# A change to a kernel

A Trainium2 kernel in raw Bass. Each change is traced through the code before it is run; then its result is given, and at the end why.

## The inputs

From the reference program:

~~~python
D_MODEL = 1024
BATCH = 1
SEQ = 256
DEPTH = 2
GRID_W = 64
CTX_LEN = 256
HEAD_DIM = 64
BLOCK = 128
WINDOW = 128
ROPE_BASE = 10000.0
NORM_EPS = 1e-6
NEG_INF = -1e30
N_BRANCH = 4
BRANCH_WIDTH = 256
RW_HEADS = 4
RW_WIDTH = RW_HEADS * HEAD_DIM
RW_DECAY_LORA = 64
RW_AAA_LORA = 64
RW_MV_LORA = 32
RW_GATE_LORA = 128
RW_GN_EPS = 64e-5
SW_HEADS = 4
SW_KV_HEADS = 2
MLA_HEADS = 4
MLA_NOPE = 64
MLA_ROPE = 32
MLA_V = 64
MLA_Q_RANK = 256
MLA_KV_RANK = 128
GA_HEADS = 4
GA_KV_HEADS = 2
D_FF = 3584
N_EXPERTS = 8
TOP_K = 2
D_FF_EXPERT = 3584
MOE_BLOCK = 128
IN_WIDTHS = (4 * RW_WIDTH,
             SW_HEADS * HEAD_DIM, SW_KV_HEADS * HEAD_DIM, SW_KV_HEADS * HEAD_DIM,
             MLA_Q_RANK, MLA_KV_RANK, MLA_ROPE,
             GA_HEADS * HEAD_DIM, GA_KV_HEADS * HEAD_DIM, GA_KV_HEADS * HEAD_DIM,
             N_BRANCH * D_MODEL)
kernel_name = 'hybrid_flow_backbone'
~~~

The reference program's inputs, by name, type and shape:

~~~text
x: float32 [1, 256, 1024]
c: float32 [1, 1024]
ctx: float32 [1, 256, 1024]
c_ctx: float32 [1024]
w_mod: float32 [2, 1024, 6144]
b_mod: float32 [2, 6144]
norm1: float32 [2, 1024]
norm2: float32 [2, 1024]
w_in: float32 [2, 1024, 6560]
w_branch: float32 [2, 4, 256, 1024]
w_out: float32 [2, 1024, 1024]
rw_mu: float32 [2, 2, 1024]
rw_w0: float32 [2, 2, 256]
rw_w1: float32 [2, 2, 256, 64]
rw_w2: float32 [2, 2, 64, 256]
rw_a0: float32 [2, 2, 256]
rw_a1: float32 [2, 2, 256, 64]
rw_a2: float32 [2, 2, 64, 256]
rw_v0: float32 [1, 256]
rw_v1: float32 [1, 256, 32]
rw_v2: float32 [1, 32, 256]
rw_g1: float32 [2, 256, 128]
rw_g2: float32 [2, 128, 256]
rw_k_k: float32 [2, 256]
rw_k_a: float32 [2, 256]
rw_r_k: float32 [2, 256]
rw_ln_w: float32 [2, 256]
rw_ln_b: float32 [2, 256]
sw_sink: float32 [2, 4]
mla_q_norm: float32 [2, 256]
mla_w_uq: float32 [2, 256, 384]
mla_kv_norm: float32 [2, 128]
mla_w_ukv: float32 [2, 128, 512]
ga_q_norm: float32 [2, 64]
ga_k_norm: float32 [2, 64]
ffn_w1: float32 [1, 1024, 3584]
ffn_w3: float32 [1, 1024, 3584]
ffn_w2: float32 [1, 3584, 1024]
moe_router: float32 [1, 1024, 8]
moe_w1: float32 [1, 8, 1024, 3584]
moe_w3: float32 [1, 8, 1024, 3584]
moe_w2: float32 [1, 8, 3584, 1024]
final_norm: float32 [1024]
~~~

## The kernel

This version passes the check below. Parts that the changes do not touch are left out, as marked.

~~~python
import numpy as np
import concourse.bass as bass
from concourse import mybir
from contextlib import ExitStack
P = 128
D = 1024
KD = D // P
CTX = 256
LAT = 256
TOK = CTX + LAT
DEPTH = 2
UW = 2048
UC = UW // KD
RING = 4
MOE_RING = 7
HALF = UW // 2
CH = 128
NCH = TOK // CH
HD = 64
EXPERTS = 8
FF = 3584
FT = FF // P
# ... lines 23 to 28 stand in the diff
I32 = mybir.dt.int32
F32R = mybir.dt.float32r
VEC = {}
_n = 0
for _name, _w in (("c", 8), ("cc", 8), ("b_mod", 96), ("norm1", 16), ("norm2", 16), ("final", 8), ("mu", 32),
                  ("w0", 8), ("a0", 8), ("v0", 2), ("k_k", 4), ("k_a", 4), ("r_k", 4), ("ln_w", 4), ("ln_b", 4),
                  ("mla_q", 4), ("mla_kv", 2), ("ga_q", 2), ("ga_k", 2), ("sink", 8), ("eps", 1), ("eps_kk", 1),
# ... lines 36 to 56 left out
MIXER_UNITS = PROJ_UNITS + MERGE_UNITS + OUT_UNITS
FFN_IN_UNITS, FFN_OUT_UNITS = 2 * PAIRS, FT // 2
DENSE_UNITS = 2 * MOD_UNITS + 2 * MIXER_UNITS + FFN_IN_UNITS + FFN_OUT_UNITS
LAYER_UNITS = ([MOD_UNITS + u for u in range(MIXER_UNITS + FFN_IN_UNITS + FFN_OUT_UNITS)],
               [DENSE_UNITS - MIXER_UNITS + u for u in range(MIXER_UNITS)])
HALVES = [(u, b) for units in LAYER_UNITS for u in units for b in range(2)]
LAYER_END = (2 * len(LAYER_UNITS[0]), len(HALVES))
LAYER_START = (0, LAYER_END[0])
ATT_AT, GATE_AT = 8, 2 * PROJ_UNITS
OUT_AT = GATE_AT + 2 * MERGE_UNITS
# ... lines 67 to 73 stand in the diff
TH_, AH_, GH_, VH_ = 16, 17, 18, 19
LW_, Q_, A_, KDIR_ = 20, 22, 24, 26
HATS_ = 28
Y_, VT_ = 18, 14
# ... lines 78 to 80 left out
QC, KC, VC, PB, PTB, SB = 20, 24, 28, 30, 34, 36
# ... lines 82 to 89 left out
        rows, cols = key
# ... lines 91 to 94 left out
    def tick(self, sem, *step):
        self.count[sem.name] = self.count.get(sem.name, 0) + 1
        self.marks[step] = (sem.name, self.count[sem.name])
        return sem, 1
# ... lines 99 to 104 left out
def backbone(nc, wstream, small, vecs, consts, router, xin, out, known):
    book = Book(known)
    ALU, ACT, AX = mybir.AluOpType, mybir.ActivationFunctionType, mybir.AxisListType
    ctx = ExitStack()
    with ctx:
        def sb(name, shape, dt=F32):
            return ctx.enter_context(nc.sbuf_tensor(name, shape, dt))
        def sem(name):
            return ctx.enter_context(nc.semaphore(name))
# ... lines 114 to 131 left out
        half = sb("half", [P, 2, 2, NCH])
# ... lines 133 to 138 left out
        mx = sb("mx", [P, 4])
        nm = sb("nm", [P, 4])
        dn = sb("dn", [P, 4])
        es = sb("es", [P, 4])
        rs = sb("rs", [P, 4])
        bank = [ctx.enter_context(nc.psum_tensor(f"bank{i}", [P, TOK], F32)) for i in range(8)]
        unit_loaded = [sem(f"unit_loaded{i}") for i in range(RING)]
        moe_loaded = [sem(f"moe_loaded{i}") for i in range(MOE_RING)]
# ... lines 147 to 149 left out
        products = sem("products")
# ... lines 151 to 153 left out
        tick = book.tick
        by_name = {s.name: s for s in (unit_used, products, vectors, scalars, pooled)}
        def done(*step):
            name, value = book.known.get(step, ("products", 1))
            return by_name[name], value
        def T(i, n=1):
            return arena[:, i, :] if n == 1 else arena[:, i:i + n, :]
        def V(name, i=0, n=1):
            return vec[:, VEC[name] + i:VEC[name] + i + n]
        def C(name, n=128, at=0):
            return cn[:, CN[name] + at:CN[name] + at + n]
        def S(name, at=0, n=128):
# ... lines 166 to 176 left out
        def X(d, i, j):
# ... lines 178 to 212 left out
        def attention_products(l):
            q, a = slice(lo(l), TOK), slice(0, TOK)
            return [(SWQ, P, q, "features"), (SWQ + 1, P, q, "features"),
# ... lines 216 to 219 left out
                    (GAK, P, a, "features"), (GAV, P, a, "tokens")]
        router_w = sb("router_w", [P, KD, EXPERTS])
        logit, pick1, pick2 = sb("logit", [P, 2, 8]), sb("pick1", [P, 2, 8]), sb("pick2", [P, 2, 8])
        scan8, gate8, rank8 = sb("scan8", [P, 2, 8]), sb("gate8", [P, 2, 8]), sb("rank8", [P, 2, 8])
# ... lines 224 to 231 stand in the diff
            return nc.alloc_sbuf_tensor_at(name, shape, F32R, offset=at)
        def tile_at(i):
            return arena_at + 4 * TOK * i
        wh = part("weights_high", [P, 4, HALF], high_at)
        ring_low = part("weights_low", [P, RING, UW], ring_at)
        more = T(25, 12).rearrange("p a b -> p (a b)").rearrange("p (s w) -> p s w", s=MOE_RING - RING)
# ... lines 238 to 241 left out
        h_parts = {"rwkv": (split_tiles("h_high_rwkv", 16), split_tiles("h_low_rwkv", 24)),
                   "attention": (split_tiles("h_high_attention", 28), split_tiles("h_low_attention", 36)),
                   "gates": (split_tiles("h_high_gates", 8), h_low),
                   "ffn": (split_tiles("h_high_ffn", 30), h_low)}
        y_high = (split_tiles("y_high0", 16, 4), split_tiles("y_high1", 40, 4))
        y_low = split_tiles("y_low", 0)
        m_high, m_low = split_tiles("m_high", 8), split_tiles("m_low", MT)
        hid_high, hid_low = split_tiles("hid_high", 38, 4), split_tiles("hid_low", 0, FT)
# ... lines 250 to 255 stand in the diff
        xh = part("tokens_high", [P, KD, SLOTS], tile_at(8))
        xl = part("tokens_low", [P, KD, SLOTS], tile_at(10))
        gh = part("hidden_high", [P, FT, SLOTS], tile_at(14))
        gl = part("hidden_low", [P, FT, SLOTS], hT_at)
        gact = T(12).rearrange("p (a f) -> p a f", a=2)
        ghid = T(13).rearrange("p (a f) -> p a f", a=2)
        ys = T(21, 2).rearrange("p a b -> p (a b)")
        pm = T(23).rearrange("p (g t s) -> p g t s", g=2, t=2)
        ptg = T(24)[:, 0:LAT]
        e_products, e_scalars, e_vectors = sem("e_products"), sem("e_scalars"), sem("e_vectors")
        moe_used = sem("moe_used")
# ... lines 267 to 269 left out
        def in_pass(i, *step):
            name, value = book.known.get(step, ("e_products", 1))
            s = by_name[name]
            return s, (i + 1) * per_pass(s) + value
        block = ctx.enter_context(nc.Block())
        @block.sync
        def _(sp):
            sp.dma_start(vec[:], vecs).then_inc(vec_loaded, 16)
            sp.dma_start(ring[:, 0, :], wstream[0]).then_inc(unit_loaded[0], 16)
            sp.dma_start(xT[:], xin).then_inc(x_loaded, 16)
            for u in range(1, RING):
                sp.dma_start(ring[:, u, :], wstream[u]).then_inc(unit_loaded[u], 16)
            scratch = {units[0] + u: l for l, units in enumerate(LAYER_UNITS) for u in (5, 6, 7)}
            assert all(u % RING for u in scratch)
            for u in range(RING, DENSE_UNITS):
                sp.wait_ge(unit_used, u - RING + 1)
                if u in scratch:
                    sp.wait_ge(*done("hats", scratch[u], 1, 1))
                sp.dma_start(ring[:, u % RING, :], wstream[u]).then_inc(unit_loaded[u % RING], 16)
            for s in range(MOE_RING):
                if s < RING:
                    sp.wait_ge(unit_used, DENSE_UNITS - (DENSE_UNITS - 1 - s) % RING)
                else:
                    sp.wait_ge(*done("root", ("n2", 1)))
                sp.dma_start(moe_slot(s)[0], wstream[DENSE_UNITS + s]).then_inc(moe_loaded[s], 16)
            with sp.Fori(1, EXPERTS * MOE_UNITS // MOE_RING) as i:
                for s in range(MOE_RING):
                    sp.wait_ge(moe_used, MOE_RING * i + (MOE_UNITS + s - MOE_RING + 1))
# ... lines 298 to 311 stand in the diff
        @block.tensor
        def _(pe):
            def mod_unit(l, m):
                u = m if l == 0 else LAYER_UNITS[1][0] - MOD_UNITS + m
                pe.wait_ge(unit_loaded[u % RING], 16 * (u // RING + 1))
                return ring[:, u % RING, :]
            def mm(o, lhsT, rhs, first=True, last=True):
                return nc.tensor.matmul(o, lhsT, rhs, start=first, stop=last)
            def three(o, left, right, first, last):
                mm(o, left[0], right[0], first, False)
                mm(o, left[0], right[1], False, False)
                return mm(o, left[1], right[0], False, last)
            half = [0]
            def next_half():
# ... lines 326 to 328 left out
                pe.wait_ge(*done("weights low", j))
# ... lines 330 to 334 left out
            def project(o, w, stage, l, cols, width=P):
                high, low = h_parts[stage]
                for k in range(KD):
                    pe.wait_ge(*done("h low", stage, l, k))
                    left = (w[0][:, k * P:k * P + width], w[1][:, k * P:k * P + width])
# ... lines 340 to 371 left out
            def low_rank(l):
# ... lines 373 to 387 left out
                for j in range(2):
                    pe.wait_ge(*done("kk square", l, j))
                    mm(bank[j][:], C("heads"), T(TMP_ + j)).then_inc(*tick(products, "kk sum", l, j))
# ... lines 391 to 572 left out
            def attention_in(l):
                outs = attention_products(l)
                for n, (dst, width, cols, kind) in enumerate(outs):
# ... lines 576 to 584 left out
                    else:
                        high, low = h_parts["attention"]
# ... lines 587 to 628 left out
            def attention(l):
                units = heads_of(l)
                for n in range(len(units) + 3):
                    if n < len(units):
# ... lines 633 to 641 left out
                        if br == 1:
                            left, right = T(QC + h)[0:96, q:q + P], T(KC + h)[0:96, 0:nk]
                        else:
                            tq, tk = ((SWQ, SWK), None, (GAQ, GAK))[br]
                            half_rows = slice(HD * (h // 2), HD * (h // 2) + HD)
                            left, right = T(tq + h % 2)[half_rows, q:q + P], T(tk)[half_rows, 0:nk]
# ... lines 648 to 672 left out
            def merge(l):
                cols = slice(lo(l), TOK)
                last = len(heads_of(l)) - 1
# ... lines 676 to 700 left out
                for t in range(KD):
# ... lines 702 to 706 left out
                    for k in range(KD):
                        at = slice(k * P, (k + 1) * P)
                        pe.wait_ge(*done("m low", l, k))
# ... lines 710 to 712 left out
            def dense_ffn(l):
                for p in range(PAIRS):
                    for part_ in range(2):
                        for c in range(2):
                            t = 2 * p + c
                            j, *w = next_half()
                            if t >= 4:
                                pe.wait_ge(*done("silu" if part_ == 0 else "hidden", l, t - 4))
                            ins = project(bank[4 * part_ + t % 4][:], w, "ffn", l, slice(0, TOK))
                            half_done(ins, j, "w1" if part_ == 0 else "w3", l, t)
                for k in range(FT):
                    j, *w = next_half()
                    pe.wait_ge(*done("hidden low", l, k))
                    for t in range(KD):
                        at = slice(t * P, (t + 1) * P)
                        if k == 0:
                            pe.wait_ge(*(done("silu", l, FT - 4 + t) if t < 4 else done("hidden", l, FT - 8 + t)))
# ... lines 730 to 765 left out
            for i in range(4):
                for k in range(4):
                    ins = nc.tensor.transpose(bank[2 + i][:, k * P:(k + 1) * P],
                                              hT[:, i % 2 * 4 + k, CTX + i // 2 * P:CTX + (i // 2 + 1) * P], C("ident"))
                ins.then_inc(*tick(products, "tokens turned", i))
            pe.wait_ge(*done("picks"))
            mm(bank[6][:, 0:8], C("tri"), pick1[:, 0, :])
            mm(bank[6][:, 8:16], C("ones"), pick1[:, 0, :], True, False)
# ... lines 774 to 856 stand in the diff
            again = pe.value_load(over_i[0:1, 0:1], min_val=0, max_val=3)
            with pe.If(again > 0):
# ... lines 859 to 864 stand in the diff
            act.dma_start(cn[:], consts).then_inc(const_loaded, 16)
            act.dma_start(sm[:], small[0]).then_inc(small_loaded, 16)
            act.dma_start(router_w[:], router).then_inc(router_loaded, 16)
            def f(o, i, func, **kw):
                return nc.scalar.activation(o, i, func, **kw)
            def own():
                act.wait_ge(scalars, book.reached(scalars))
            def root(o, i, scale, eps, *step):
                f(o, i, ACT.Sqrt, scale=scale, bias=eps).then_inc(*tick(scalars, *step))
# ... lines 874 to 878 left out
            def h_high(stage, l, k, cols):
                high, _ = h_parts[stage]
                f(high[:, k, cols], hT[:, k, cols], ACT.Copy).then_inc(*tick(scalars, "h high", stage, l, k))
# ... lines 882 to 895 left out
            def weights_high(upto):
                while split[0] < upto:
# ... lines 898 to 901 left out
                    if j >= 4:
                        act.wait_ge(*done("used", j - 4))
                    f(wh[:, j % 4, :], ring[:, u % RING, cols], ACT.Copy).then_inc(*tick(scalars, "weights high", j))
            act.wait_ge(vec_loaded, 16)
            f(csil[:], V("c", 0, 16).rearrange("p (s k) -> p k s", s=2), ACT.Silu).then_inc(*tick(scalars, "silu c"))
# ... lines 907 to 915 left out
            for l in range(DEPTH):
# ... lines 917 to 926 left out
                for t in range(8):
                    act.wait_ge(*done("f product", l, t))
                    f(T(t), bank[t % 4][:], ACT.Copy).then_inc(*tick(scalars, "f", l, t))
                    f(T(R_ + t), bank[t % 4][:], ACT.Copy, scale=mu0[:, t:t + 1]).then_inc(*tick(scalars, "f0", l, t))
# ... lines 931 to 936 left out
                for j in range(2):
# ... lines 938 to 940 left out
                    f(T(G_ + j), bank[4 + j][:], ACT.Copy).then_inc(*tick(scalars, "g", l, j))
# ... lines 942 to 1051 left out
                for h in range(4):
                    act.wait_ge(*done("k up", l, h))
                    f(T(KC + h)[0:HD, :], bank[h][0:HD, :], ACT.Copy).then_inc(*tick(scalars, "k taken", l, h))
                for i in range(2):
                    act.wait_ge(*done("v up", l, i))
                    f(T(VC + i), bank[4 + i][:], ACT.Copy).then_inc(*tick(scalars, "v taken", l, i))
                for h in range(4):
                    act.wait_ge(*done("roped", l, len(rope_jobs) - 1))
                    f(T(KC + h)[HD:96, :], T(KPE)[HD:96, :], ACT.Copy).then_inc(*tick(scalars, "kpe spread", l, h))
                units = heads_of(l)
                scale = [HD ** -0.5, 96 ** -0.5, HD ** -0.5]
                for n in range(len(units) + 2):
                    if n < len(units):
# ... lines 1065 to 1072 left out
                        f(T(PB + n % 3)[:, 0:nk], src, ACT.Exp, scale=scale[br], bias=nm[:, n % 3:n % 3 + 1],
                          accum_out=dn[:, n % 3:n % 3 + 1]).then_inc(*tick(scalars, "exp", l, n))
                    if n >= 2:
# ... lines 1076 to 1080 left out
                        f(T(PTB + m % 2)[:, 0:nk], bank[3 + m % 2][:, 0:nk], ACT.Copy)\
                            .then_inc(*tick(scalars, "turned", l, m))
# ... lines 1083 to 1085 left out
                def y_part(y):
                    act.wait_ge(*(done("branch a", l, y) if y < 2 else done("head out", l, len(units) - 1)))
                    f(y_high[y // 4][:, y % 4, cols], T(y)[:, cols], ACT.Copy).then_inc(*tick(scalars, "y high", l, y))
                def m_part(k):
                    act.wait_ge(*done("merged", l, k // 2 * 8 + 6 + k % 2))
                    f(m_high[:, k, cols], T(MT + k)[:, cols], ACT.Copy).then_inc(*tick(scalars, "m high", l, k))
# ... lines 1092 to 1107 left out
                if l == 0:
                    weights_high(at + FFN_AT + 4)
                    for t in range(FT):
                        act.wait_ge(*done("w1", l, t))
                        if t >= 2:
                            act.wait_ge(*done("hidden", l, t - 2))
                        f(T(28 + t % 2), bank[t % 4][:], ACT.Silu).then_inc(*tick(scalars, "silu", l, t))
                        weights_high(at + FFN_AT + t // 2 * 4 + (5 if t % 2 == 0 else 8))
                    for k in range(FT):
                        weights_high(at + DOWN_AT + k + 1)
                        act.wait_ge(*done("hidden", l, k))
                        if k >= 4:
                            act.wait_ge(*done("used", at + DOWN_AT + k - 4))
                        f(hid_high[:, k % 4, :], T(k), ACT.Copy).then_inc(*tick(scalars, "hidden high", l, k))
                    modulation(1)
            for i in range(4):
                act.wait_ge(*done("tokens turned", i))
                f(ftm[:, i // 2, i % 2 * 512:i % 2 * 512 + 512], bank[2 + i][:], ACT.Copy)\
                    .then_inc(*tick(scalars, "tokens kept", i))
            act.wait_ge(*done("top two"))
            f(topd[:], topd[:], ACT.Exp).then_inc(*tick(scalars, "top exp"))
            def expert_pass(i):
# ... lines 1130 to 1172 stand in the diff
            act.wait_ge(*done("over"))
            again = act.value_load(over_i[0:1, 0:1], min_val=0, max_val=3)
            with act.If(again > 0):
# ... lines 1176 to 1181 stand in the diff
        def _(dve):
            vx = nc.vector
            def own():
                dve.wait_ge(vectors, book.reached(vectors))
            def step(ins, *name):
                ins.then_inc(*tick(vectors, *name))
            fresh = [0]
            def chain(ins):
                fresh[0] += 1
                ins.then_inc(*tick(vectors, "chain", fresh[0]))
                own()
# ... lines 1193 to 1211 left out
            def weights_low(upto):
                while split[0] < upto:
# ... lines 1214 to 1216 left out
                    dve.wait_ge(*done("weights high", j))
                    step(vx.tensor_tensor(ring_low[:, u % RING, cols], ring[:, u % RING, cols],
                                          wh[:, j % 4, :].bitcast(F32), ALU.subtract), "weights low", j)
            def h_lows(stage, l, cols):
                high, low = h_parts[stage]
                for k in range(KD):
                    dve.wait_ge(*done("h high", stage, l, k))
                    step(vx.tensor_tensor(low[:, k, cols], hT[:, k, cols], high[:, k, cols].bitcast(F32), ALU.subtract),
                         "h low", stage, l, k)
            def shift(l):
# ... lines 1227 to 1233 left out
                for t in range(8):
                    dve.wait_ge(*done("f0", l, t))
                    raw = T(t).rearrange("p (s n) -> p s n", s=2)
# ... lines 1237 to 1337 left out
            def solve(l, n):
                d, c = groups[n]
                up, low = ("0", "1") if d == 0 else ("1", "0")
# ... lines 1341 to 1355 left out
                    step(vx.tensor_tensor(FG[:, p, 0], DD[:, p, 1], mask("ident"), ALU.add), "F1", l, n, p)
# ... lines 1357 to 1363 left out
                def add(kind, b, at, name):
# ... lines 1365 to 1387 left out
                    step(vx.tensor_tensor(FG[:, p, 1], DD[:, p, 0], mask("ident"), ALU.add), "G1", l, n, p)
# ... lines 1389 to 1494 left out
            def merge(l):
# ... lines 1496 to 1503 left out
                def m_low_part(k):
                    dve.wait_ge(*done("m high", l, k))
# ... lines 1506 to 1532 left out
            for l in range(DEPTH):
# ... lines 1534 to 1542 left out
                if l == 0:
# ... lines 1544 to 1552 left out
                        step(vx.tensor_tensor(T(t), T(28 + t % 2), bank[4 + t % 4][:], ALU.mult), "hidden", l, t)
                        weights_low(at + FFN_AT + (2 * t + 7 if t % 2 == 0 else 2 * t + 6))
                    for k in range(FT):
                        weights_low(at + DOWN_AT + k + 1)
                        dve.wait_ge(*done("hidden high", l, k))
# ... lines 1558 to 1574 left out
            step(vx.tensor_tensor(topd[:], top[:, 1, :], top[:, 0, :], ALU.subtract), "top two")
            dve.wait_ge(*done("top exp"))
            chain(vx.tensor_scalar(top[:, 0, :], topd[:], 1.0, None, ALU.add))
            chain(vx.reciprocal(top[:, 0, :], top[:, 0, :]))
            chain(vx.tensor_tensor(top[:, 1, :], topd[:], top[:, 0, :], ALU.mult))
            chain(vx.tensor_tensor(gate8[:], pick1[:], top[:, 0, :].unsqueeze(2).to_broadcast([P, 2, 8]), ALU.mult))
# ... lines 1581 to 1622 stand in the diff
                                     bank[5 - 3 * (p % 2)][:, 0:LAT].rearrange("p (k t) -> p k t", k=2),
# ... lines 1624 to 1661 stand in the diff
            scale_x(("final",), slice(CTX, TOK))
            own()
            for k in range(KD):
                step(vx.tensor_scalar(hT[:, k, CTX:TOK], hT[:, k, CTX:TOK], V("final", k), None, ALU.mult), "final", k)
    return {**book.marks, **book.known_next}
def layouts(x, ctx, c, c_ctx, w_mod, b_mod, norm1, norm2, w_in, w_branch, w_out, rw_mu, rw_w0, rw_w1, rw_w2,
# ... lines 1668 to 1684 left out
    def mixer(l):
# ... lines 1686 to 1694 left out
        gates = t[:, :, 2464:]
# ... lines 1696 to 1756 left out
    tokens = np.concatenate([ctx[0], x[0]], 0)
# ... lines 1758 to 1802 left out
    put("iota", np.tile(np.arange(256.0), (P, 1)))
# ... lines 1804 to 1820 left out
~~~

## The check

Each version is built for the chip and then run in the instruction-level simulator with its race detector on. The run must end, and the outputs must be finite and agree with the reference within bounds. A version can fail by a data race, a semaphore race, a deadlock, NaN or inf, wrong values, a read of memory that it has not written, or a refusal by the build. The simulator fills memory that was never written with NaN and refuses most reads of bytes that still belong to an earlier tile.

## Change 1, to the kernel above

~~~diff
--- before.py
+++ after.py
@@ -23,6 +23,8 @@
 PAIRS = FF // UC
 SLOTS = 128
 MOE_UNITS = 3 * PAIRS
+AHEAD = 3
+PASSES = EXPERTS + 3
 MOD_UNITS = 6 * D // UC
 NEG = -1e30
 F32 = mybir.dt.float32
@@ -67,7 +69,7 @@
 FFN_AT = 2 * MIXER_UNITS
 DOWN_AT = FFN_AT + 2 * FFN_IN_UNITS
 ALL_UNITS = DENSE_UNITS + EXPERTS * MOE_UNITS
-assert MOE_UNITS % MOE_RING == 0
+assert MOE_UNITS % MOE_RING == 0 and MOE_UNITS % AHEAD == 0
 NT = 44
 R_, K_, V_, Z_ = 8, 10, 12, 14
 KK_, G_, KS_, TMP_ = 0, 2, 4, 6
@@ -224,8 +226,9 @@
         top = sb("top", [P, 2, 2])
         topd = sb("topd", [P, 2])
         over = sb("over", [P, 3, 8])
-        over_f = sb("over_f", [P, 4])
-        over_i = sb("over_i", [P, 4], I32)
+        over_f = sb("over_f", [P, 5])
+        over_i = sb("over_i", [P, 5], I32)
+        pass_rank, pass_gate = sb("pass_rank", [P, 2, PASSES + 1]), sb("pass_gate", [P, 2, PASSES + 1])
         ftm = T(0, 4).rearrange("p a b -> p (a b)").rearrange("p (t d) -> p t d", t=2)
         acc = T(4, 4).rearrange("p a b -> p (a b)").rearrange("p (k t) -> p k t", k=KD)
         def part(name, shape, at):
@@ -250,6 +253,10 @@
         def moe_slot(q):
             s = q % MOE_RING
             return (ring[:, s, :], ring_low[:, s, :]) if s < RING else (more[:, s - RING, :], more_low[:, s - RING, :])
+        more_high = part("more_weights_high", [P, UW], tile_at(37))
+        def moe_high(q):
+            a = q % AHEAD
+            return more_high[:, :] if a == 2 else wh[:, 2 * a:2 * a + 2, :].rearrange("p a w -> p (a w)")
         def half_at(j):
             u, b = HALVES[j]
             return u, slice(b * HALF, (b + 1) * HALF)
@@ -298,14 +305,24 @@
                     sp.dma_start(moe_slot(s)[0], wstream[MOE_RING * i + (DENSE_UNITS + s)]).then_inc(moe_loaded[s], 16)
             sp.wait_ge(*done("over"))
             again = sp.value_load(over_i[0:1, 0:1], min_val=0, max_val=3)
+            def load(first, j, q):
+                s = q % MOE_RING
+                sp.wait_ge(moe_used, j * MOE_UNITS + ((EXPERTS + 1) * MOE_UNITS + q - MOE_RING + 1))
+                sp.dma_start(moe_slot(s)[0], wstream[first + q]).then_inc(moe_loaded[s], 16)
+            def first_unit(j):
+                e = sp.value_load(over_i[0:1, bass.ds(j + 1, 1)], min_val=0, max_val=EXPERTS - 1)
+                return sp.snap(e * MOE_UNITS + DENSE_UNITS)
+            first = first_unit(0)
+            for q in range(AHEAD):
+                load(first, 0, q)
             with sp.If(again > 0):
                 with sp.Fori(0, again) as j:
-                    e = sp.value_load(over_i[0:1, bass.ds(j + 1, 1)], min_val=0, max_val=EXPERTS - 1)
-                    first = sp.snap(e * MOE_UNITS + DENSE_UNITS)
-                    for q in range(MOE_UNITS):
-                        s = q % MOE_RING
-                        sp.wait_ge(moe_used, j * MOE_UNITS + ((EXPERTS + 1) * MOE_UNITS + q - MOE_RING + 1))
-                        sp.dma_start(moe_slot(s)[0], wstream[first + q]).then_inc(moe_loaded[s], 16)
+                    first = first_unit(j)
+                    for q in range(AHEAD, MOE_UNITS):
+                        load(first, j, q)
+                    first = first_unit(j + 1)
+                    for q in range(AHEAD):
+                        load(first, j + 1, q)
             sp.wait_ge(*done("final", KD - 1))
             sp.dma_start(out, hT[:, :, CTX:TOK]).then_inc(out_stored, 16)
             sp.wait_ge(out_stored, 16)
@@ -774,83 +791,90 @@
             mm(bank[6][:, 8:16], C("tri"), pick1[:, 1, :], False, True)
             mm(bank[6][:, 16:24], C("ones"), pick1[:, 0, :], True, False)
             mm(bank[6][:, 16:24], C("ones"), pick1[:, 1, :], False, True).then_inc(*tick(products, "ranks"))
+            def gather_tokens(b):
+                for k in range(4):
+                    for t in range(2):
+                        ins = mm(bank[b][:, k * P:(k + 1) * P], ftm[:, t, (4 * b + k) * P:(4 * b + k + 1) * P],
+                                 pm[:, 0, t, :], t == 0, t == 1)
+                return ins
+            def scatter_rows(g):
+                for c in range(2):
+                    ins = mm(bank[g % 2][:, c * LAT:(c + 1) * LAT], ys[:, (2 * g + c) * P:(2 * g + c + 1) * P], ptg)
+                return ins
             def expert_pass(i):
-                def three(o, left, cols, v, first, last):
-                    low = moe_slot(v // 2)[1][:, v % 2 * HALF + cols.start:v % 2 * HALF + cols.stop]
-                    mm(o, left[0], wh[:, v % 4, cols], first, False)
-                    mm(o, left[0], low, False, False)
-                    return mm(o, left[1], wh[:, v % 4, cols], False, last)
+                def three(o, left, cols, q, first, last):
+                    high, low = moe_high(q), moe_slot(q)[1]
+                    mm(o, left[0], high[:, cols], first, False)
+                    mm(o, left[0], low[:, cols], False, False)
+                    return mm(o, left[1], high[:, cols], False, last)
                 book.again(moe_used)
-                def half(ins, v):
-                    ins.then_inc(*tick(moe_used if v % 2 else e_products, "half", v))
-                pe.wait_ge(*in_pass(i, "tokens picked"))
-                pe.wait_ge(*in_pass(i - 1, "added", 3))
-                for b in range(2):
-                    for k in range(4):
-                        for t in range(2):
-                            ins = mm(bank[b][:, k * P:(k + 1) * P], ftm[:, t, (4 * b + k) * P:(4 * b + k + 1) * P],
-                                     pm[:, 0, t, :], t == 0, t == 1)
-                    ins.then_inc(*tick(e_products, "gathered", b))
-                for t in range(2):
-                    ins = nc.tensor.transpose(bank[2][:, t * P:(t + 1) * P], pm[:, 1, t, :], C("ident"))
-                ins.then_inc(*tick(e_products, "gates turned"))
                 def turn_hidden(p):
                     pe.wait_ge(*in_pass(i, "hidden", p))
-                    if p >= 2:
-                        pe.wait_ge(*in_pass(i, "hidden low", p - 2))
-                    elif p == 1:
-                        pe.wait_ge(*in_pass(i, "gates kept"))
-                    else:
-                        pe.wait_ge(*in_pass(i - 1, "hidden low", PAIRS - 2))
+                    pe.wait_ge(*(in_pass(i, "hidden low", p - 2) if p >= 2 else in_pass(i - 1, "hidden low", PAIRS - 2 + p)))
                     for c in range(2):
                         ins = nc.tensor.transpose(bank[5 - 3 * (p % 2)][:, c * P:(c + 1) * P],
                                                   ghid[:, p % 2, c * P:(c + 1) * P], C("ident"))
                     ins.then_inc(*tick(e_products, "hidden turned", p))
+                def scatter_last(g):
+                    if g < 2:
+                        pe.wait_ge(*in_pass(i - 1, "y kept", g))
+                        pe.wait_ge(*in_pass(i - 1, "gathered low", g))
+                    else:
+                        pe.wait_ge(*in_pass(i, "added", g - 2))
+                    scatter_rows(g).then_inc(*tick(e_products, "scattered", g))
                 for p in range(PAIRS):
-                    for k in range(KD):
-                        v = 4 * p + k // 2
-                        if k % 2 == 0:
-                            pe.wait_ge(*in_pass(i, "low", v))
-                        if k == 0:
-                            if p == 0:
-                                pe.wait_ge(*in_pass(i, "gathered low", 1))
-                            if p < 2:
-                                pe.wait_ge(*in_pass(i - 1, "hidden", PAIRS - 2 + p))
-                            else:
-                                pe.wait_ge(*in_pass(i, "hidden", p - 2))
-                        ins = three(bank[3 + p % 2][:], (xh[:, k, :], xl[:, k, :]),
-                                    slice(k % 2 * TOK, (k % 2 + 1) * TOK), v, k == 0, k == KD - 1)
-                        if k % 2:
-                            half(ins, v)
+                    for b in range(2):
+                        q = 2 * p + b
+                        pe.wait_ge(*(in_pass(i, "low", q) if q >= AHEAD else in_pass(i - 1, "next low", q)))
+                        if q == 0:
+                            pe.wait_ge(*in_pass(i - 1, "gathered low", 1))
+                        if b == 0:
+                            pe.wait_ge(*(in_pass(i, "hidden", p - 2) if p >= 2 else in_pass(i - 1, "hidden", PAIRS - 2 + p)))
+                        for k in range(4):
+                            ins = three(bank[3 + p % 2][:], (xh[:, 4 * b + k, :], xl[:, 4 * b + k, :]),
+                                        slice(k * TOK, (k + 1) * TOK), q, b == 0 and k == 0, b == 1 and k == 3)
+                        ins.then_inc(*tick(moe_used, "used", q))
                     if p:
                         turn_hidden(p - 1)
-                turn_hidden(PAIRS - 1)
+                    if p == 1:
+                        for g in range(2):
+                            scatter_last(g)
+                    if p == 2:
+                        for g in range(2, 4):
+                            scatter_last(g)
+                    if p == 3:
+                        pe.wait_ge(*in_pass(i, "gates picked"))
+                        pe.wait_ge(*in_pass(i, "added", 2))
+                        for t in range(2):
+                            ins = nc.tensor.transpose(bank[0][:, t * P:(t + 1) * P], pm[:, 1, t, :], C("ident"))
+                        ins.then_inc(*tick(e_products, "gates turned"))
+                pe.wait_ge(*in_pass(i, "tokens picked"))
+                for b in range(2):
+                    pe.wait_ge(*(in_pass(i, "added", 3) if b else in_pass(i, "gates kept")))
+                    gather_tokens(b).then_inc(*tick(e_products, "gathered", b))
                 for q in range(PAIRS):
                     if q == 0:
                         pe.wait_ge(*in_pass(i - 1, "y kept", 0))
                         pe.wait_ge(*in_pass(i - 1, "y kept", 1))
-                    if q >= PAIRS - 1 or q == 0:
-                        pe.wait_ge(*in_pass(i, "hidden low", PAIRS - 2 if q == 0 else PAIRS - 1))
+                        pe.wait_ge(*in_pass(i, "hidden low", PAIRS - 2))
+                    if q == PAIRS - 1:
+                        pe.wait_ge(*in_pass(i, "hidden low", PAIRS - 1))
+                    pe.wait_ge(*in_pass(i, "low", 2 * PAIRS + q))
                     for c in range(2):
-                        v = 4 * PAIRS + 2 * q + c
-                        pe.wait_ge(*in_pass(i, "low", v))
                         for n in range(2):
                             ins = three(bank[6 + n][:], (gh[:, 2 * q + c, :], gl[:, 2 * q + c, :]),
-                                        slice(n * 512, n * 512 + 512), v,
+                                        slice(c * D + n * 512, c * D + n * 512 + 512), 2 * PAIRS + q,
                                         q == 0 and c == 0, q == PAIRS - 1 and c == 1)
-                        half(ins, v)
-                pe.wait_ge(*in_pass(i, "y kept", 0))
-                pe.wait_ge(*in_pass(i, "y kept", 1))
-                for g in range(4):
-                    if g >= 2:
-                        pe.wait_ge(*in_pass(i, "added", g - 2))
-                    for c in range(2):
-                        ins = mm(bank[g % 2][:, c * LAT:(c + 1) * LAT], ys[:, (2 * g + c) * P:(2 * g + c + 1) * P], ptg)
-                    ins.then_inc(*tick(e_products, "scattered", g))
+                    ins.then_inc(*tick(moe_used, "used", 2 * PAIRS + q))
+                    if q == 0:
+                        turn_hidden(PAIRS - 1)
                 book.known_next[("pass", e_products.name)] = book.reached(e_products)
             pe.sem_inc(e_products, per_pass(e_products))
             pe.sem_inc(moe_used, MOE_UNITS)
             pe.wait_ge(*done("tokens kept", 3))
+            pe.wait_ge(*done("first picked"))
+            for b in range(2):
+                gather_tokens(b).then_inc(*tick(products, "first gathered", b))
             with pe.Fori(0, EXPERTS) as i:
                 expert_pass(i)
             pe.wait_ge(*done("over"))
@@ -859,6 +883,12 @@
                 with pe.Fori(0, again) as j:
                     book.again(e_products)
                     expert_pass(j + EXPERTS)
+            pe.wait_ge(*done("last kept", 0))
+            pe.wait_ge(*done("last kept", 1))
+            for g in range(4):
+                if g >= 2:
+                    pe.wait_ge(*done("last added", g - 2))
+                scatter_rows(g).then_inc(*tick(products, "last scattered", g))
             mean_square(("final",), slice(CTX, TOK))
         @block.scalar
         def _(act):
@@ -1130,43 +1160,49 @@
                 def keep(o, src, after, *name):
                     act.wait_ge(*in_pass(i, *after))
                     f(o, src, ACT.Copy).then_inc(*tick(e_scalars, *name))
-                def high(v):
-                    q = v // 2
-                    if v % 2 == 0:
-                        act.wait_ge(moe_loaded[q % MOE_RING], i * (16 * MOE_UNITS // MOE_RING) + 16 * (q // MOE_RING + 1))
-                    if v >= 4:
-                        act.wait_ge(*in_pass(i, "half", v - 4))
-                    else:
-                        act.wait_ge(*in_pass(i - 1, "half", 2 * MOE_UNITS - 4 + v))
-                    f(wh[:, v % 4, :], moe_slot(q)[0][:, v % 2 * HALF:v % 2 * HALF + HALF], ACT.Copy)\
-                        .then_inc(*tick(e_scalars, "high", v))
-                for v in range(4):
-                    high(v)
-                for b in range(2):
-                    keep(xh[:, 4 * b:4 * b + 4, :], bank[b][:].rearrange("p (k t) -> p k t", k=4), ("gathered", b),
-                         "gathered kept", b)
-                keep(ptg, bank[2][:, 0:LAT], ("gates turned",), "gates kept")
+                def high(q):
+                    act.wait_ge(moe_loaded[q % MOE_RING], i * (16 * MOE_UNITS // MOE_RING) + 16 * (q // MOE_RING + 1))
+                    act.wait_ge(*in_pass(i, "used", q - AHEAD))
+                    f(moe_high(q), moe_slot(q)[0], ACT.Copy).then_inc(*tick(e_scalars, "high", q))
+                def next_high(q):
+                    act.wait_ge(moe_loaded[q], (i + 1) * (16 * MOE_UNITS // MOE_RING) + 16)
+                    act.wait_ge(*in_pass(i, "used", MOE_UNITS - AHEAD + q))
+                    f(moe_high(q), moe_slot(q)[0], ACT.Copy).then_inc(*tick(e_scalars, "next high", q))
                 def keep_hidden(p):
                     keep(gh[:, 2 * p:2 * p + 2, :],
                          bank[5 - 3 * (p % 2)][:, 0:LAT].rearrange("p (k t) -> p k t", k=2), ("hidden turned", p),
                          "hidden kept", p)
                 for p in range(PAIRS):
-                    for v in (4, 5, 6):
-                        high(4 * p + v)
-                    act.wait_ge(*in_pass(i, "half", 4 * p + 3))
-                    if p < 2:
-                        act.wait_ge(*in_pass(i - 1, "hidden", PAIRS - 2 + p))
-                    else:
-                        act.wait_ge(*in_pass(i, "hidden", p - 2))
+                    high(2 * p + AHEAD)
+                    act.wait_ge(*in_pass(i, "used", 2 * p + 1))
+                    act.wait_ge(*(in_pass(i, "hidden", p - 2) if p >= 2 else in_pass(i - 1, "hidden", PAIRS - 2 + p)))
                     f(gact[:, p % 2, :], bank[3 + p % 2][:, 0:UC], ACT.Silu).then_inc(*tick(e_scalars, "silu", p))
-                    high(4 * p + 7)
+                    high(2 * p + AHEAD + 1)
                     if p:
                         keep_hidden(p - 1)
-                keep_hidden(PAIRS - 1)
-                for v in range(4 * PAIRS + 4, 2 * MOE_UNITS):
-                    high(v)
-                keep(ys[:, 0:512], bank[6][:], ("half", 2 * MOE_UNITS - 1), "y kept", 0)
+                    if p == 3:
+                        keep(ptg, bank[0][:, 0:LAT], ("gates turned",), "gates kept")
+                for b in range(2):
+                    keep(xh[:, 4 * b:4 * b + 4, :], bank[b][:].rearrange("p (k t) -> p k t", k=4), ("gathered", b),
+                         "gathered kept", b)
+                for q in range(2 * PAIRS + AHEAD, MOE_UNITS):
+                    high(q)
+                    if q == 2 * PAIRS + AHEAD:
+                        keep_hidden(PAIRS - 1)
+                for q in range(AHEAD):
+                    next_high(q)
+                keep(ys[:, 0:512], bank[6][:], ("used", MOE_UNITS - 1), "y kept", 0)
+                act.wait_ge(*in_pass(i, "y kept", 0))
+                f(es[:, 3:4], V("eps"), ACT.Copy)
                 book.known_next[("pass", e_scalars.name)] = book.reached(e_scalars)
+            for q in range(AHEAD):
+                act.wait_ge(moe_loaded[q], 16)
+                f(moe_high(q), moe_slot(q)[0], ACT.Copy).then_inc(*tick(scalars, "first high", q))
+            for b in range(2):
+                act.wait_ge(*done("first gathered", b))
+                f(xh[:, 4 * b:4 * b + 4, :], bank[b][:].rearrange("p (k t) -> p k t", k=4), ACT.Copy)\
+                    .then_inc(*tick(scalars, "first kept", b))
+            own()
             act.sem_inc(e_scalars, per_pass(e_scalars))
             with act.Fori(0, EXPERTS) as i:
                 expert_pass(i)
@@ -1176,6 +1212,7 @@
                 with act.Fori(0, again) as j:
                     book.again(e_scalars)
                     expert_pass(j + EXPERTS)
+            f(es[:, 3:4], V("eps"), ACT.Copy).then_inc(*tick(scalars, "last kept", 0))
             act.wait_ge(*done("residual", 1, 2, KD - 1))
             squares(("final",), slice(CTX, TOK))
         @block.vector
@@ -1581,42 +1618,57 @@
             chain(vx.tensor_tensor(scan8[:], pick2[:], top[:, 1, :].unsqueeze(2).to_broadcast([P, 2, 8]), ALU.mult))
             chain(vx.tensor_tensor(gate8[:], gate8[:], scan8[:], ALU.add))
             step(vx.tensor_tensor(pick1[:], pick1[:], pick2[:], ALU.add), "picks")
+            vx.memset(pass_rank[:], -1.0)
+            vx.memset(pass_gate[:], 0.0)
             own()
             dve.wait_ge(*done("ranks"))
             chain(vx.tensor_tensor(rank8[:], bank[6][:, 0:16].rearrange("p (t e) -> p t e", t=2), pick1[:], ALU.mult))
             chain(vx.tensor_scalar(rank8[:], rank8[:], 1.0, None, ALU.subtract))
             chain(vx.tensor_scalar(over[:, 0, :], bank[6][:, 16:24], SLOTS + 0.5, None, ALU.is_gt))
             chain(vx.tensor_tensor_scan(over[:, 1, :], C("ones", 8), over[:, 0, :], 0.0, ALU.mult, ALU.add))
+            chain(vx.memset(over_f[:], 0.0))
             chain(vx.tensor_copy(over_f[:, 0:1], over[:, 1, 7:8]))
-            for j in range(3):
+            vx.tensor_copy(pass_rank[:, :, 0:EXPERTS], rank8[:])
+            chain(vx.tensor_copy(pass_gate[:, :, 0:EXPERTS], gate8[:]))
+            def pick_tokens(e):
+                for t in range(2):
+                    ins = vx.tensor_scalar(pm[:, 0, t, :], C("iota", SLOTS), pass_rank[:, t, bass.ds(e, 1)], None,
+                                           ALU.is_equal)
+                return ins
+            step(pick_tokens(0), "first picked")
+            for j in range(PASSES - EXPERTS):
                 chain(vx.scalar_tensor_tensor(over[:, 2, :], over[:, 1, :], float(j + 1), over[:, 0, :],
                                               ALU.is_equal, ALU.mult))
+                chosen = over[:, 2, :].unsqueeze(1).to_broadcast([P, 2, EXPERTS])
+                for table, column in ((rank8, pass_rank), (gate8, pass_gate)):
+                    chain(vx.tensor_tensor(scan8[:], table[:], chosen, ALU.mult))
+                    chain(vx.reduce_sum(column[:, :, EXPERTS + j], scan8[:], AX.X))
+                chain(vx.tensor_scalar(pass_rank[:, :, EXPERTS + j], pass_rank[:, :, EXPERTS + j], float(SLOTS), None,
+                                       ALU.subtract))
                 chain(vx.tensor_tensor(over[:, 2, :], over[:, 2, :], C("lane8", 8), ALU.mult))
                 chain(vx.reduce_sum(over_f[:, j + 1:j + 2], over[:, 2, :], AX.X))
             step(vx.tensor_copy(over_i[:], over_f[:]), "over")
+            vx.memset(ys[:], 0.0)
+            vx.memset(ptg, 0.0)
             chain(vx.memset(acc[:], 0.0))
-            def expert_pass(i, e, first_slot):
-                iota = C("iota", SLOTS, first_slot)
+            def add_rows(g):
+                rows_of = acc[:, 2 * g:2 * g + 2, :]
+                return vx.tensor_tensor(rows_of, rows_of, bank[g % 2][:].rearrange("p (c t) -> p c t", c=2), ALU.add)
+            def expert_pass(i):
+                dve.wait_ge(*in_pass(i - 1, "gates turned"))
                 for t in range(2):
-                    if t == 0:
-                        dve.wait_ge(*in_pass(i - 1, "gates turned"))
-                    vx.tensor_scalar(pm[:, 0, t, :], iota, rank8[:, t, bass.ds(e, 1)], None, ALU.is_equal)
-                    ins = vx.tensor_scalar(pm[:, 1, t, :], iota, rank8[:, t, bass.ds(e, 1)],
-                                           gate8[:, t, bass.ds(e, 1)], ALU.is_equal, ALU.mult)
-                ins.then_inc(*tick(e_vectors, "tokens picked"))
-                def low(v):
-                    at = slice(v % 2 * HALF, v % 2 * HALF + HALF)
-                    raw, rest = moe_slot(v // 2)
-                    dve.wait_ge(*in_pass(i, "high", v))
-                    vx.tensor_tensor(rest[:, at], raw[:, at], wh[:, v % 4, :].bitcast(F32), ALU.subtract)\
-                        .then_inc(*tick(e_vectors, "low", v))
-                for v in range(4):
-                    low(v)
-                for b in range(2):
-                    dve.wait_ge(*in_pass(i, "gathered kept", b))
-                    vx.tensor_tensor(xl[:, 4 * b:4 * b + 4, :], bank[b][:].rearrange("p (k t) -> p k t", k=4),
-                                     xh[:, 4 * b:4 * b + 4, :].bitcast(F32), ALU.subtract)\
-                        .then_inc(*tick(e_vectors, "gathered low", b))
+                    ins = vx.tensor_scalar(pm[:, 1, t, :], C("iota", SLOTS), pass_rank[:, t, bass.ds(i, 1)],
+                                           pass_gate[:, t, bass.ds(i, 1)], ALU.is_equal, ALU.mult)
+                ins.then_inc(*tick(e_vectors, "gates picked"))
+                def rest(q):
+                    raw, low = moe_slot(q)
+                    return vx.tensor_tensor(low, raw, moe_high(q).bitcast(F32), ALU.subtract)
+                def low(q):
+                    dve.wait_ge(*in_pass(i, "high", q))
+                    rest(q).then_inc(*tick(e_vectors, "low", q))
+                def add_last(g):
+                    dve.wait_ge(*in_pass(i, "scattered", g))
+                    add_rows(g).then_inc(*tick(e_vectors, "added", g))
                 def hidden_low(p):
                     dve.wait_ge(*in_pass(i, "hidden kept", p))
                     vx.tensor_tensor(gl[:, 2 * p:2 * p + 2, :],
@@ -1624,38 +1676,59 @@
                                      gh[:, 2 * p:2 * p + 2, :].bitcast(F32), ALU.subtract)\
                         .then_inc(*tick(e_vectors, "hidden low", p))
                 for p in range(PAIRS):
-                    for v in (4, 5, 6):
-                        low(4 * p + v)
+                    low(2 * p + AHEAD)
                     dve.wait_ge(*in_pass(i, "silu", p))
                     if p >= 2:
                         dve.wait_ge(*in_pass(i, "hidden turned", p - 2))
                     vx.tensor_tensor(ghid[:, p % 2, :], gact[:, p % 2, :], bank[3 + p % 2][:, UC:2 * UC], ALU.mult)\
                         .then_inc(*tick(e_vectors, "hidden", p))
-                    low(4 * p + 7)
+                    low(2 * p + AHEAD + 1)
                     if p:
                         hidden_low(p - 1)
-                hidden_low(PAIRS - 1)
-                for v in range(4 * PAIRS + 4, 2 * MOE_UNITS):
-                    low(v)
-                dve.wait_ge(*in_pass(i, "half", 2 * MOE_UNITS - 1))
+                    if p in (1, 2):
+                        add_last(2 * p - 2)
+                        add_last(2 * p - 1)
+                    if p == 5:
+                        dve.wait_ge(*in_pass(i - 1, "gathered", 1))
+                        pick_tokens(i + 1).then_inc(*tick(e_vectors, "tokens picked"))
+                for b in range(2):
+                    dve.wait_ge(*in_pass(i, "gathered kept", b))
+                    vx.tensor_tensor(xl[:, 4 * b:4 * b + 4, :], bank[b][:].rearrange("p (k t) -> p k t", k=4),
+                                     xh[:, 4 * b:4 * b + 4, :].bitcast(F32), ALU.subtract)\
+                        .then_inc(*tick(e_vectors, "gathered low", b))
+                for q in range(2 * PAIRS + AHEAD, MOE_UNITS):
+                    low(q)
+                    if q == 2 * PAIRS + AHEAD:
+                        hidden_low(PAIRS - 1)
+                for q in range(AHEAD):
+                    dve.wait_ge(*in_pass(i, "next high", q))
+                    rest(q).then_inc(*tick(e_vectors, "next low", q))
+                dve.wait_ge(*in_pass(i, "used", MOE_UNITS - 1))
                 vx.tensor_copy(ys[:, 512:1024], bank[7][:]).then_inc(*tick(e_vectors, "y kept", 1))
-                for g in range(4):
-                    dve.wait_ge(*in_pass(i, "scattered", g))
-                    part = acc[:, 2 * g:2 * g + 2, :]
-                    vx.tensor_tensor(part, part, bank[g % 2][:].rearrange("p (c t) -> p c t", c=2), ALU.add)\
-                        .then_inc(*tick(e_vectors, "added", g))
-                dve.wait_ge(*in_pass(i, "added", 3))
+                dve.wait_ge(*in_pass(i, "y kept", 1))
                 vx.memset(mx[:, 3:4], 0.0)
                 book.known_next[("pass", e_vectors.name)] = book.reached(e_vectors)
+            for q in range(AHEAD):
+                raw, low = moe_slot(q)
+                dve.wait_ge(*done("first high", q))
+                vx.tensor_tensor(low, raw, moe_high(q).bitcast(F32), ALU.subtract)
+            for b in range(2):
+                dve.wait_ge(*done("first kept", b))
+                step(vx.tensor_tensor(xl[:, 4 * b:4 * b + 4, :], bank[b][:].rearrange("p (k t) -> p k t", k=4),
+                                      xh[:, 4 * b:4 * b + 4, :].bitcast(F32), ALU.subtract), "first low", b)
+            own()
             dve.sem_inc(e_vectors, per_pass(e_vectors))
             with dve.Fori(0, EXPERTS) as i:
-                expert_pass(i, i, 0)
+                expert_pass(i)
             again = dve.value_load(over_i[0:1, 0:1], min_val=0, max_val=3)
             with dve.If(again > 0):
                 with dve.Fori(0, again) as j:
                     book.again(e_vectors)
-                    e = dve.value_load(over_i[0:1, bass.ds(j + 1, 1)], min_val=0, max_val=EXPERTS - 1)
-                    expert_pass(j + EXPERTS, e, SLOTS)
+                    expert_pass(j + EXPERTS)
+            step(vx.memset(mx[:, 3:4], 0.0), "last kept", 1)
+            for g in range(4):
+                dve.wait_ge(*done("last scattered", g))
+                step(add_rows(g), "last added", g)
             own()
             for t in range(KD):
                 residual(1, 2, t, acc_tokens(t))
~~~

### Trace

1. Hunks in order.
 - Constants: `AHEAD = 3`, `PASSES = 11`; the assert gains `MOE_UNITS % AHEAD == 0`.
 - Buffers: `over_f` and `over_i` grow to 5 columns; `pass_rank` and `pass_gate` are [128,2,12]; `more_high` sits at arena tile 37, and `moe_high(q)` picks one of three high buffers.
 - sync: three loads ahead of the `If`, then loads of units 3..41 and the next three per extra pass (`moe_used`, `moe_loaded`).
 - tensor: whole-unit matmuls; scatter moved into the next pass, gather into the previous one; banks 0 and 1 shared by gather, gates and scatter; ticks renamed from `"half", v` to `"used", q` on `moe_used`.
 - scalar: `high`, `next_high`, `first high`, `first kept`, and small copies to `es`.
 - vector: per-pass tables, `pick_tokens`, `low`, `next low`, deferred adds, and a tail.

2. Sizes. `UC = 2048/8 = 256`, `PAIRS = 3584/256 = 14`, `MOE_UNITS = 42`. 42 divides by 7 and by 3, so the assert holds and slot and high-buffer phases repeat each pass. `more_high` is 2048 × 4 = 8192 bytes; a tile is 2048 bytes, so it covers tiles 37..40. `more = T(25, 12)` covers 25..36, `ptg` 24, and `gh` 14..20 (3584 elements). These do not meet it. The place of `more_low` is in lines left out and stays open. The new tables add about 200 bytes per partition; no space question arises.

3. Do the loads match their waits? Per slot a pass brings 42/7 = 6 loads, or 96. In pass 7 `next_high(0)` wants `(7+1)*96+16 = 784`. The main loop ends at 768, and the load before the `If` gives 784. For its own wait, `load(first, 0, 0)` wants `9*42-6 = 372`. `moe_used` starts with 42 from `sem_inc`, and unit 35 of pass 7 brings it to `42+294+36 = 372`. Slot 0 was last used by unit 35, so the reload follows its use. The last `first_unit(j + 1)` reads column at most 4 of the five, and `chain(vx.memset(over_f[:], 0.0))` has filled it.

4. High and low buffers. `high(3)` overwrites buffer 0 after `("used", 0)`; the matmul had waited for the low part of unit 0, so both readers are finished. `rest(q)` writes a low slot last read by unit q-7, and `high(q)` has waited for unit q-3. For the first three, `act` has passed `"tokens turned"`, which follows the dense matmuls on the PE, and `"top two"`, which follows earlier vector writes. These closings presume that `("used", q)` resolves to `moe_used` inside the pass, which its tick does.

5. Banks 0 and 1 within a pass. `scatter_last(0)` waits for both halves of `ys` and for `"gathered low", 0` of the previous pass. g = 2 waits for `"added", 0`. The gates transpose into bank 0 waits for `"added", 2`. The gather into bank 0 waits for `"gates kept"`, that into bank 1 for `"added", 3`. Each handover has a completion wait. Across the first pass the `sem_inc` calls stand in for a full pass, after `own()` on scalar and vector. `ys` and `ptg` are zeroed before that `own()`, so the first scatter adds zero.

6. The renamed tick: are the new names unique? Helpers store by bare step: `self.marks[step] = (sem.name, self.count[sem.name])`. New code marks `("used", 0)` to `("used", 41)` through `tick(moe_used, "used", q)`. The dense code reads the same shape of key: `act.wait_ge(*done("used", j - 4))` in `weights_high`, and `done("used", at + DOWN_AT + k - 4)`. `done` looks up `book.known.get(step, ("products", 1))`. Both keys are two-element tuples of `"used"` and an integer. In contrast `("hidden", p)` and dense `("hidden", l, t)` differ in length, and so do the `"silu"` keys. The old `("half", v)` did not meet any printed dense key.

7. Which mark wins? The body of `half_done`, which presumably makes the dense mark, is left out. Whatever it records under `("used", 0)`, the printed expert code assigns that dictionary entry again, and it is traced after `mod_unit`, `project` and `dense_ffn` have run on the tensor queue. The expert pass is traced twice, and both traces give `("moe_used", q + 1)` after `book.again(moe_used)`. The returned dictionary `{**book.marks, ...}` therefore holds `("used", 0) -> ("moe_used", 1)`. The waits take `known`, whose entries come under these step names; a build that uses those marks sees this value. `by_name` must contain `moe_used`, since `in_pass` already looked it up for odd `"half"` marks; the line that adds it is left out.

8. Run the dense start. Scalar copies halves j = 0, 1, 2 and 3 into `wh`. At j = 4 it waits for `done("used", 0)`, which is now `moe_used >= 1`. Who raises `moe_used`? Only `pe.sem_inc(moe_used, MOE_UNITS)` and the expert passes, all after both layers on the tensor queue. Vector waits at `done("weights high", 4)`, and tensor at `done("weights low", 4)`. So tensor never reaches the `sem_inc`, and scalar never passes j = 4. That is a closed cycle on every schedule. Sync holds no increment of `moe_used` either.

9. Could a first dense wait avoid the overwritten range? `HALVES` starts at index 0, `LAYER_START[0]` is 0, and j = 4..45 all ask for keys 0..41. A layer's mixer alone has at least `2 * PROJ_UNITS` halves, so the range is entered at once in layer 0.

10. Remaining places. The scatter tail waits for `"last kept"` 0 and 1 and for `"last added"` before reusing banks 0 and 1. `pick_tokens(i + 1)` reads column 11 at most of twelve, and column 11 holds -1 from the memset, so it picks no token. `bass.ds(e, 1)` with e = 0 is a plain slice. These places show no fault that could come before layer 0.

11. Weighing. The key collision comes first, long before any expert work, and does not depend on timing. What remains uncertain is only unseen code of `Book` and `half_done`. The forecast is a hang in layer 0: scalar waiting for `moe_used`, with vector and tensor behind it.

Verdict before the run: it deadlocks (chance of passing: 7 in 100).

### Result

The version deadlocked.

~~~text
DeadlockException: Deadlock detected!
simulate(): machine quiescent with 20 timeline(s) still parked — deadlock:
  core 0 I-133: parked on SemWait { wait: SyncWait { sync_type: semaphore, id: 119, ant_name: Some("vectors"), wait_mode: sem_ge_imm, wait_value: Some(220), wait_reg: None }, receive_overhead_ns: 0 }
  core 0 I-14902: parked on SemWait { wait: SyncWait { sync_type: semaphore, id: 125, ant_name: Some("moe_used"), wait_mode: sem_ge_imm, wait_value: Some(1), wait_reg: None }, receive_overhead_ns: 8 }
  core 0 I-1492: parked on SemWait { wait: SyncWait { sync_type: semaphore, id: 119, ant_name: Some("vectors"), wait_mode: sem_ge_imm, wait_value: Some(52), wait_reg: None }, receive_overhead_ns: 12 }
  core 0 I-18479: parked on SemWait { wait: SyncWait { sync_type: semaphore, id: 120, ant_name: Some("scalars"), wait_mode: sem_ge_imm, wait_value: Some(57), wait_reg: None }, receive_overhead_ns: 7 }
[cut]
~~~

## Trying a fix

Steps 6 to 8 found it: `I-14902`, parked on `moe_used` at 1, fits the dense `done("used", 0)` answered by the expert mark. A repair must give the expert tick its own key at both marks and all five readers; the dense name has left-out users.

~~~diff
--- before.py
+++ after.py
@@ -834,5 +834,5 @@
                             ins = three(bank[3 + p % 2][:], (xh[:, 4 * b + k, :], xl[:, 4 * b + k, :]),
                                         slice(k * TOK, (k + 1) * TOK), q, b == 0 and k == 0, b == 1 and k == 3)
-                        ins.then_inc(*tick(moe_used, "used", q))
+                        ins.then_inc(*tick(moe_used, "expert used", q))
                     if p:
                         turn_hidden(p - 1)
@@ -866,5 +866,5 @@
                                         slice(c * D + n * 512, c * D + n * 512 + 512), 2 * PAIRS + q,
                                         q == 0 and c == 0, q == PAIRS - 1 and c == 1)
-                    ins.then_inc(*tick(moe_used, "used", 2 * PAIRS + q))
+                    ins.then_inc(*tick(moe_used, "expert used", 2 * PAIRS + q))
                     if q == 0:
                         turn_hidden(PAIRS - 1)
@@ -1163,9 +1163,9 @@
                 def high(q):
                     act.wait_ge(moe_loaded[q % MOE_RING], i * (16 * MOE_UNITS // MOE_RING) + 16 * (q // MOE_RING + 1))
-                    act.wait_ge(*in_pass(i, "used", q - AHEAD))
+                    act.wait_ge(*in_pass(i, "expert used", q - AHEAD))
                     f(moe_high(q), moe_slot(q)[0], ACT.Copy).then_inc(*tick(e_scalars, "high", q))
                 def next_high(q):
                     act.wait_ge(moe_loaded[q], (i + 1) * (16 * MOE_UNITS // MOE_RING) + 16)
-                    act.wait_ge(*in_pass(i, "used", MOE_UNITS - AHEAD + q))
+                    act.wait_ge(*in_pass(i, "expert used", MOE_UNITS - AHEAD + q))
                     f(moe_high(q), moe_slot(q)[0], ACT.Copy).then_inc(*tick(e_scalars, "next high", q))
                 def keep_hidden(p):
@@ -1175,5 +1175,5 @@
                 for p in range(PAIRS):
                     high(2 * p + AHEAD)
-                    act.wait_ge(*in_pass(i, "used", 2 * p + 1))
+                    act.wait_ge(*in_pass(i, "expert used", 2 * p + 1))
                     act.wait_ge(*(in_pass(i, "hidden", p - 2) if p >= 2 else in_pass(i - 1, "hidden", PAIRS - 2 + p)))
                     f(gact[:, p % 2, :], bank[3 + p % 2][:, 0:UC], ACT.Silu).then_inc(*tick(e_scalars, "silu", p))
@@ -1192,5 +1192,5 @@
                 for q in range(AHEAD):
                     next_high(q)
-                keep(ys[:, 0:512], bank[6][:], ("used", MOE_UNITS - 1), "y kept", 0)
+                keep(ys[:, 0:512], bank[6][:], ("expert used", MOE_UNITS - 1), "y kept", 0)
                 act.wait_ge(*in_pass(i, "y kept", 0))
                 f(es[:, 3:4], V("eps"), ACT.Copy)
@@ -1704,5 +1704,5 @@
                     dve.wait_ge(*in_pass(i, "next high", q))
                     rest(q).then_inc(*tick(e_vectors, "next low", q))
-                dve.wait_ge(*in_pass(i, "used", MOE_UNITS - 1))
+                dve.wait_ge(*in_pass(i, "expert used", MOE_UNITS - 1))
                 vx.tensor_copy(ys[:, 512:1024], bank[7][:]).then_inc(*tick(e_vectors, "y kept", 1))
                 dve.wait_ge(*in_pass(i, "y kept", 1))
~~~

The dense `done("used", ...)` should again find the dense marks, and the expert waits still find `moe_used` with counts 1 to 42. No count and no buffer changes. The risk is a second fault in the expert passes, which the deadlock kept from running: a race around banks 0 and 1, or an overlap of `more_high` with the left-out `more_low`. The printed waits of those passes close, so a pass is the likelier outcome. Chance of passing: 82 in 100.

The patched version failed with a data race.

~~~text
RaceCondition: Single-core race (core 0)
WRITE(es) without proper synchronization with prior op WRITE(es) which is Activation instruction #1849, but this WRITE is only synchronized with Activation instructions through #1848.
Prior Instruction I-18364 : ACT Activation wait:S[e_scalars]>=R[Activation_tmp_18361] out=[dt.float32@es_set+3:[[4, 128], [1, 1]]] in=[dt.float32@vec_set+240:[[243, 128], [1, 1]], 0, 1, 0] func=ActivationFunctionType.Copy 
Current Instruction I-18368 : ACT Activation out=[dt.float32@es_set+3:[[4, 128], [1, 1]]] in=[dt.float32@vec_set+240:[[243, 128], [1, 1]], 0, 1, 0] func=ActivationFunctionType.Copy  update:S[scalars]++1
~~~

### A second try, on top of the first

The deadlock is gone; the run now reaches a race that it hid. `I-18364`, Activation instruction #1849, is the in-pass copy to `es[:, 3:4]` behind the wait for `"y kept", 0`. It carries no tick. `I-18368` is the copy ticked `"last kept", 0`: it writes the same column, holds no wait and is ordered only through #1848. From pass to pass the next `"y kept", 0` wait closes the gap; after the last pass nothing does. The vector tail has the same shape: an unticked `vx.memset(mx[:, 3:4], 0.0)`, then the one ticked `"last kept", 1`. The change added both tails. The second writes only carry a tick, so each can take a target no pass writes. Column 3 of `dn` and `nm` serves: the printed indexing is `n % 3`. A tick inside the pass would change its count.

~~~diff
--- before.py
+++ after.py
@@ -1213,5 +1213,5 @@
                     book.again(e_scalars)
                     expert_pass(j + EXPERTS)
-            f(es[:, 3:4], V("eps"), ACT.Copy).then_inc(*tick(scalars, "last kept", 0))
+            f(dn[:, 3:4], V("eps"), ACT.Copy).then_inc(*tick(scalars, "last kept", 0))
             act.wait_ge(*done("residual", 1, 2, KD - 1))
             squares(("final",), slice(CTX, TOK))
@@ -1726,5 +1726,5 @@
                     book.again(e_vectors)
                     expert_pass(j + EXPERTS)
-            step(vx.memset(mx[:, 3:4], 0.0), "last kept", 1)
+            step(vx.memset(nm[:, 3:4], 0.0), "last kept", 1)
             for g in range(4):
                 dve.wait_ge(*done("last scattered", g))
~~~

The two tail writes no longer meet the last in-pass writes of `es` and `mx`, while both ticks and their order behind the `"y kept"` waits stay. No semaphore count and no allocation changes. A left-out use of column 3 in `dn` or `nm` would likely lie in attention, long synchronized by then. What remains is the unrun tail: the last scatter, its adds and the values. Their printed waits close. Chance of passing: 84 in 100.

The patched version passed the check.

The first run confirms that the renaming removes the deadlock; the second confirms that with both column moves the check passes, though nothing was run on a chip. The patch cures the shared key and the double write, and gives up no part of the change. Both writes of each pair store the same value, and no printed line reads the column, so the second try changes no value that the printed code uses: it removes an unordered overlap that the check refuses. The move from `mx` to `nm` was not tested alone. That column 3 of `dn` and `nm` is free is read from printed indexing and rests partly on left-out lines.

## Why change 1 failed

The deciding rule comes from the code: `tick` files each mark under its bare step, so one key has one mark, and the mark traced later answers the earlier waits too. The earlier kernel ticked `"half"`, so the dense entries stood untouched.

A chip would be harmed too: the emitted wait can never be met, and the Trainium skill's page on debugging hangs lists unsatisfiable semaphore waits as a cause of hangs.

The second fault has its own rule, which the race message bears out: a second write to the same SBUF bytes needs an order that covers the completion of the first, on one engine as well. An unticked write offers no count of its own to wait for, so a later tick, an explicit drain or another target can serve. Before the change no printed line wrote these columns again after the last pass: the vector tail went from the loop to `own()`.

The trace in hindsight. The forecast of a deadlock was right, by the true cause. Step 6 found the shared key and step 8 followed it to the closed cycle. Step 5 is false in one place: "`scatter_last(0)` waits for both halves of `ys`". For g = 0 it waits only for `in_pass(i - 1, "y kept", 0)`; g = 1 waits for `"y kept", 1`. This does no harm: g = 0 and 1 read columns 0 to 511, and g = 2 and 3, issued later, read 512 to 1023. Step 10 checked the tail's waits but not its small writes to `es` and `mx`; the race sat there, hidden until the deadlock was gone, and the patched version no longer has it. Steps 7 and 8 rested on the left-out `half_done`, `Book` and the line that puts `moe_used` into `by_name`; the printed wait value and the first try's run settle that the expert mark won.

To carry over. When a change adds or renames a recorded step in a kernel whose waits are looked up by name, compare the new key, length and integer range included, with every key already recorded elsewhere, because a later mark silently redirects earlier waits; and check that an SBUF write repeated on the same bytes after a loop is ordered behind the loop's last one, even on the same engine.
